# A change to a kernel

A Trainium2 kernel in raw Bass. Each change is traced through the code before it is run; then its result is given, and at the end why.

## The inputs

From the reference program:

~~~python
D_MODEL = 1024
BATCH = 1
SEQ = 256
DEPTH = 2
GRID_W = 64
CTX_LEN = 256
HEAD_DIM = 64
ROPE_BASE = 10000.0
EPS = 1e-6
NEG_INF = -1e30
ATTN_SCALE = HEAD_DIM ** -0.5
Q_BLOCK = 128
CHUNK = 128
A_GROUPS = 4
A_GROUP_DIM = 128
A_WIDTH = A_GROUPS * A_GROUP_DIM
B_HEADS = 4
B_QK_WIDTH = 2 * B_HEADS * HEAD_DIM
B_V_DIM = 2 * HEAD_DIM
B_V_WIDTH = B_HEADS * B_V_DIM
KV_START = 2 * A_WIDTH + B_QK_WIDTH
EVEN_IN = 2 * A_WIDTH + 2 * B_QK_WIDTH + B_V_WIDTH
EVEN_OUT = A_WIDTH + B_V_WIDTH
C_HEADS = 16
C_KV_HEADS = 4
C_GROUP = C_HEADS // C_KV_HEADS
WINDOW = 128
C_Q_WIDTH = C_HEADS * HEAD_DIM
C_KV_WIDTH = C_KV_HEADS * HEAD_DIM
C_IN = C_Q_WIDTH + 2 * C_KV_WIDTH
FFN_HIDDEN = ((8 * D_MODEL + 3 * 256 - 1) // (3 * 256)) * 256
N_EVEN = (DEPTH + 1) // 2
N_ODD = DEPTH // 2
CHUNK_2 = 64
SWA_HEADS = 8
SWA_KV_HEADS = 2
SWA_GROUP = SWA_HEADS // SWA_KV_HEADS
SWA_WINDOW = 128
SWA_WIN_CHUNKS = (SWA_WINDOW + CHUNK_2 - 1) // CHUNK_2
RWKV_HEADS = 4
RWKV_W_RANK = 64
def setup_inputs(seed=0):
    out = dict(first_inputs(seed))
    for name, value in second_inputs(seed + 1).items():
        if name != "x":
            out[name + "_2"] = value
    return out
def setup_inputs(seed=0):
    import zlib
    import numpy as np
    out = dict(_drawn_inputs(seed))
    spreads = {}
    factors = {'norm1_g': 4.962,
     'norm2_g': 4.889,
     'sgu_b': 2.839,
     'diff_lq1': 8.0,
     'diff_lk1': 2.965,
     'diff_lq2': 2.913,
     'diff_subln_g': 6.918,
     'odd_sink': 8.0,
     'swa_sinks_2': 8.0,
     'rwkv_w_up_2': 4.546,
     'rwkv_a0_2': 8.0,
     'rwkv_k_k_2': 6.424,
     'rwkv_k_a_2': 4.824,
     'rwkv_gn_g_2': 5.117,
     'rwkv_gn_b_2': 8.0,
     'gate_bias_2': 4.828,
     'router_b_2': 5.618}
    for name, (base, spread) in spreads.items():
        noise = np.random.default_rng([zlib.crc32(name.encode()), seed]).standard_normal(out[name].shape)
        drawn = base * np.exp(spread * noise) if base else spread * noise
        out[name] = __import__('jax').numpy.asarray(drawn.astype(out[name].dtype))
    for name, factor in factors.items():
        out[name] = (out[name] * factor).astype(out[name].dtype)
    return out
~~~

## The kernel

This version passes the check below. Parts that the changes do not touch are left out, as marked.

~~~python
from contextlib import ExitStack
from itertools import product
import numpy as np
import concourse.bass as bass
from concourse import mybir
F32 = mybir.dt.float32
F32R = mybir.dt.float32r
U32 = mybir.dt.uint32
ALU = mybir.AluOpType
ACT = mybir.ActivationFunctionType
AX_X = mybir.AxisListType.X
P = 128
D = 1024
KD = D // P
# ... lines 15 to 24 left out
TILES = [(k, rank, 1 if kind is HALF else n, kind) for k, (rank, kinds) in enumerate(ROUNDS) for n, kind in enumerate(kinds)]
HOSTED = {1: 0, 2: 1, 4: 2, 6: 3}
# ... lines 27 to 39 stand in the diff
NEG = -1e30
OUT_OF_LIST = -3e38
# ... lines 42 to 54 left out
for _l in range(2):
    PARAM_COLS += [(f"{n}_{_l}", w) for n, w in (
# ... lines 57 to 64 left out
    at, out = 0, {}
# ... lines 66 to 69 left out
PO, NPAR = offsets(PARAM_COLS)
# ... lines 71 to 77 left out
def constants():
    c = np.zeros((P, NCON), np.float32)
    def put(name, value):
        a, b = CO[name]
        c[:value.shape[0], a:b] = value.reshape(value.shape[0], -1)
    i, j = np.arange(P)[:, None], np.arange(P)[None, :]
    put("ident", (i == j).astype(np.float32))
    put("rows", (i % 32 == np.arange(8)[None, :]).astype(np.float32))
    put("mean_d", np.full((P, P), 1.0 / D, np.float32))
    put("mean_e", np.full((P, P), 1.0 / P, np.float32))
    put("blk64", (i // 64 == j // 64).astype(np.float32))
    half = j % 32 < 16
    put("rot", np.where(half & (i == j + 16), -1.0, np.where(~half & (i == j - 16), 1.0, 0.0)).astype(np.float32))
    put("dup0", ((i < 64) & (j % 64 == i)).astype(np.float32))
    put("dup1", ((i >= 64) & (j % 64 == i - 64)).astype(np.float32))
    t = np.arange(T)
    nf = HD // 4
    inv = np.float32(10000.0) ** (-np.arange(nf, dtype=np.float32) / np.float32(nf))
    ang = np.stack([(t // 64).astype(np.float32)[:, None] * inv, (t % 64).astype(np.float32)[:, None] * inv], 1)
    ang = np.broadcast_to(ang[:, :, None, :], (T, 2, 2, nf)).reshape(T, HD).T
    put("cos", np.tile(np.cos(ang), (2, 1)).astype(np.float32))
    put("sin", np.tile(np.sin(ang), (2, 1)).astype(np.float32))
    def mask(allowed, extra=0):
        m = np.zeros((P, 2, T + extra), np.float32)
        for q in range(2):
            m[:, q, :T] = np.where(allowed(q * P + i, np.arange(T)[None, :]), 0.0, NEG)
        return m
    put("band", mask(lambda q, k: np.abs(q - k) <= 128, TC))
    put("swa", mask(lambda q, k: (k // 64 <= q // 64) & (k // 64 >= q // 64 - 2)))
    put("causal", mask(lambda q, k: k <= q))
    put("chunks", mask(lambda q, k: k // 64 <= q // 64))
    put("sel8", np.broadcast_to((np.arange(8)[:, None] == np.arange(8)[None, :])[:, :, None], (8, 8, P)).astype(np.float32))
    r, c64 = i % 64, np.arange(64)[None, :]
    strict, incl = r < c64, r <= c64
    put("pairmask", np.stack([strict, incl, strict, incl], 1).astype(np.float32))
    low = (r // 2 == c64 // 2) & (r > c64)
    high = (r // 2 == c64 // 2) & (r < c64)
    put("inv0", -low.astype(np.float32))
    put("inv0t", -high.astype(np.float32))
    lev = [((r // (2 * s) == c64 // (2 * s)) & (r // s < c64 // s)) for s in (2, 4, 8, 16, 32)]
    put("levels", np.stack(lev, 1).astype(np.float32))
    put("ident64", (r == c64).astype(np.float32))
    put("segs", np.broadcast_to((t % 64 != 0).astype(np.float32), (P, T)))
    put("iota8", np.broadcast_to(np.arange(8, dtype=np.float32), (P, 8)))
    return c
# ... lines 123 to 131 stand in the diff
SWA_OPEN, FOX_OPEN = (3, 4), 4
MERGED = 8
# ... lines 134 to 138 left out
def mixer_fill():
# ... lines 140 to 144 left out
    gate(sum(SWA_OPEN) + STEPS // 2 * PAIR_FILL + sum(SWA_TAIL))
# ... lines 146 to 150 left out
    gate(FOX_OPEN + STEPS // 2 * PAIR_FILL + sum(FOX_TAIL))
# ... lines 152 to 164 left out
    assert sum(n for kind, n in order if kind == "gate") == len(PAIRS) * KD
    assert sum(n for kind, n in order if kind == "branch") == len(PAIRS)
# ... lines 167 to 169 left out
    for kind, n in mixer_fill():
# ... lines 171 to 178 left out
def stream_plan():
# ... lines 180 to 189 left out
        for kk in range(KD):
# ... lines 191 to 196 left out
        for kk in range(KD):
            for c in range(n):
                blocks.append((name, idx, kk * P, col + c * P, P))
    def ada_rows(g):
        for kk in range(KD):
            for c in range(CHUNK):
                blocks.append(("ada_w", (g // 12,), kk * P, (CHUNK * (g % 12) + c) * P, P))
# ... lines 204 to 213 left out
    for g in range(ADA_FIRST):
        ada_rows(g)
# ... lines 216 to 220 left out
    for g in range(ADA_FIRST, ADA_EVEN):
        ada_rows(g)
# ... lines 223 to 226 left out
    projections.append(len(blocks) // CHUNK)
# ... lines 228 to 235 stand in the diff
        ffn("ffn_w_in", half * FH * P, "ffn_w_in", (1,), HID + half * FH * P, "ffn_w_out", (1,), (1,), half * FH * P)
    for l in range(2):
# ... lines 238 to 242 left out
        for kk in range(KD):
# ... lines 244 to 246 left out
        for kk in range(KD):
# ... lines 248 to 250 left out
        for kind, first, count in mixer_chunks():
# ... lines 252 to 254 left out
            else:
                for i, j in PAIRS[first:first + count]:
                    tiles("w_branch_2", (l,), [j * P], BR_K[i], sum(BR_K[:i]) * P)
# ... lines 258 to 264 left out
        else:
            for e in range(EXPERTS):
# ... lines 267 to 272 left out
                for half in range(2):
                    for f in range(FH):
                        for c in range(KD // 2):
# ... lines 276 to 282 stand in the diff
        def sem(name):
            return ctx.enter_context(nc.semaphore(name))
        with ExitStack() as streaming:
            ring = streaming.enter_context(nc.sbuf_tensor("ring", [P, RING, CHUNK * P], F32))
            WH = streaming.enter_context(nc.sbuf_tensor("WH", [P, SPLIT, CHUNK * P], F32R))
            WL = streaming.enter_context(nc.sbuf_tensor("WL", [P, SPLIT, CHUNK * P], F32R))
        with ExitStack() as weighing:
            weighing.enter_context(nc.sbuf_tensor("under_slots", [P, (RING + 2 * SPLIT) * CHUNK * P], F32))
            YEH = weighing.enter_context(nc.sbuf_tensor("YEH", [P, 2, D], F32R))
            YEL = weighing.enter_context(nc.sbuf_tensor("YEL", [P, 2, D], F32R))
        with ExitStack() as late:
            late.enter_context(nc.sbuf_tensor("under_late", [P, (RING + 2 * SPLIT) * CHUNK * P + KD * TT + NPAR + CO["rot"][0]], F32))
# ... lines 295 to 297 left out
        with ExitStack() as rounding:
            rounding.enter_context(nc.sbuf_tensor("under_rounded", [P, (RING + 2 * SPLIT) * CHUNK * P], F32))
            XR = rounding.enter_context(nc.sbuf_tensor("XR", [P, KD, TT], F32R))
        with ExitStack() as spare:
            spare.enter_context(nc.sbuf_tensor("under_x_low_more", [P, (RING + 2 * SPLIT) * CHUNK * P + KD * TT + X_MORE_AT], F32))
            X_LOW_MORE = spare.enter_context(nc.sbuf_tensor("X_LOW_MORE", [P, KD - X_LOW_TILES, T], F32R))
        with ExitStack() as second:
            second.enter_context(nc.sbuf_tensor("under_x_low", [P, (RING + 2 * SPLIT) * CHUNK * P + KD * TT + NPAR + X_LOW_AT], F32))
            X_LOW = second.enter_context(nc.sbuf_tensor("X_LOW", [P, X_LOW_TILES, T], F32R))
        slots = sb("slots", RING + 2 * SPLIT, CHUNK * P)
        X = sb("X", KD, TT)
        par = sb("par", NPAR)
        con = sb("con", NCON)
# ... lines 311 to 315 left out
        with ExitStack() as feed_forward:
            def ffb(name, *shape, dt=F32):
                return feed_forward.enter_context(nc.sbuf_tensor(name, [P, *shape], dt))
# ... lines 319 to 322 left out
        with ExitStack() as projecting:
            PH = projecting.enter_context(nc.sbuf_tensor("PH", [P, KD, TT], F32R))
            projecting.enter_context(nc.sbuf_tensor("gap0", [P, 4096], F32))
# ... lines 326 to 328 left out
        with ExitStack() as routing:
            def rtb(name, *shape, dt=F32):
                return routing.enter_context(nc.sbuf_tensor(name, [P, *shape], dt))
# ... lines 332 to 349 left out
        with ExitStack() as ending:
            ending.enter_context(nc.sbuf_tensor("under_tokens", [P, 2 * KD * TT], F32))
# ... lines 352 to 356 left out
        EARLY_HI, EARLY_LO = (buffer[:, :, NARROW:NARROW + T + 2] for buffer in (AH, AL))
# ... lines 358 to 367 stand in the diff
            return bank[7][:, 96:96 + T] if n < 6 else bank[n - 6][:, 0:T]
        MEAN = bank[7]
        def pr(name, a=0, b=None):
            lo, hi = PO[name]
            return par[:, lo + a:(hi if b is None else lo + b)]
# ... lines 373 to 375 left out
        def view(at, *shape):
            n = int(np.prod(shape))
            assert at + n <= SCR
            v = S[:, at:at + n]
            if len(shape) == 2:
                v = v.rearrange("p (a b) -> p a b", a=shape[0])
            if len(shape) == 3:
                v = v.rearrange("p (a b c) -> p a b c", a=shape[0], b=shape[1])
            return v
        def small(at, n):
            return smalls[:, at:at + n]
# ... lines 387 to 413 left out
        mx, nm, sm, es, rc, r2 = (small(4 * n, 4) for n in range(6))
        nsink = small(24, 32)
# ... lines 416 to 421 stand in the diff
        VT = view(14336, 4, TT)
        ST6 = view(AT, 16, 6)
        MV2 = view(AT + 96, 16, 2)
# ... lines 425 to 431 stand in the diff
            return K1[:, j, :] if j < 2 else Q1[:, j - 2, :]
# ... lines 433 to 488 left out
        def place(i, t):
            _, rank, side, _ = TILES[i]
# ... lines 491 to 506 left out
        w_loaded = [sem(f"w_loaded{i}") for i in range(RING)]
        w_taken, w_read = sem("w_taken"), sem("w_read")
        n_square_sum = sem("norm_square_sum")
        piece_moved = [sem(f"piece_moved{i}") for i in range(max(PREP_SLOTS + SPLIT, PAIR_SLOTS))]
        pair_hi, pair_taken, pair_begun = sem("pair_hi"), sem("pair_taken"), sem("pair_begun")
        pair_read = sem("pair_read")
# ... lines 513 to 518 stand in the diff
        act_tmp = sem("act_tmp")
        silu_c = sem("silu_c")
        ada_row, ada_copied = sem("ada_row"), sem("ada_copied")
        ada_done, rows_clear = sem("ada_done"), sem("rows_clear")
# ... lines 523 to 538 left out
        diff_sq, diff_mean, diff_root = sem("diff_sq"), sem("diff_mean"), sem("diff_root")
# ... lines 540 to 577 left out
        def units_odd():
            us = []
            for hp, qt, par in product(range(8), range(2), range(2)):
                h, b, kv = 2 * hp + par, par * HD, hp // 2
                us.append(unit(Q1[b:b + HD, hp, qt * P:(qt + 1) * P], KD1[b:b + HD, kv, :], TT,
                               cn("band", qt * TT, (qt + 1) * TT), h,
                               [V1[:, t, kv * HD:(kv + 1) * HD] for t in range(4)],
                               CAT1[:, hp, qt * P:(qt + 1) * P], half=b))
            return us
        def units_second(l):
# ... lines 588 to 600 left out
            for hp, qt, par in product(range(2), range(2), range(2)):
                b, nk = par * HD, (qt + 1) * P
# ... lines 603 to 606 left out
        def turned_out(kind, s, nk):
            if kind == "odd":
                return bank[4 + s % 2][:, 0:nk]
            return bank[4][:, 0:nk] if kind == "even" else bank[4][:, s % 2 * T:s % 2 * T + nk]
        def turned_in(kind, s, nk):
            if kind == "odd":
                return ET4[:, s % 4, 0:nk]
            slot = ET[:, s // 2 % 2, :]
            return slot[:, 0:nk] if kind == "even" else slot[:, s % 2 * T:s % 2 * T + nk]
        def pv_bank(kind):
            return bank[6 if kind == "odd" else 5]
# ... lines 618 to 624 left out
        block = ctx.enter_context(nc.Block())
        @block.sync
        def _(sp):
            def slot_left(n):
                if whole(n):
# ... lines 630 to 635 stand in the diff
                if g >= PREP_SLOTS:
                    sp.wait_ge(piece_moved[g % PREP_SLOTS], 48 * (g // PREP_SLOTS))
                sp.dma_start(prep_low(g), stream[GATES_OF_ALL[g]]).then_inc(piece_moved[g % PREP_SLOTS], 16)
            def gate_stored(g):
                sp.wait_ge(prep_lo, g + 1)
                sp.dma_start(high_parts[g], prep_high(g)).then_inc(piece_moved[g % PREP_SLOTS], 16)
                sp.dma_start(low_parts[g], prep_low(g)).then_inc(piece_moved[g % PREP_SLOTS], 16)
            def gate_parts(g):
                s = split_index(GATES_OF_ALL[g])
                if g % len(GATE_AT[0]) == 0:
                    for i in range(PREP_SLOTS):
                        sp.wait_ge(piece_moved[i], 48 * preps_in(i, PREP_ENDS[1 + g // len(GATE_AT[0])]))
                sp.wait_ge(split_begun, s - SPLIT + 2)
                sp.dma_start(WH[:, s % SPLIT, :].bitcast(F32), high_parts[g]).then_inc(piece_moved[PREP_SLOTS + s % SPLIT], 16)
                sp.dma_start(WL[:, s % SPLIT, :].bitcast(F32), low_parts[g]).then_inc(piece_moved[PREP_SLOTS + s % SPLIT], 16)
            first_par, first_con = slice(0, FIRST_PAR), slice(0, FIRST_CON)
            sp.dma_start(par[:, first_par], params[:, first_par]).then_inc(cond_in, 16)
            for s in range(RING):
                sp.dma_start(ring[:, s, :], stream[s]).then_inc(w_loaded[s], 16)
                if s == 0:
                    sp.dma_start(con[:, first_con], consts[:, first_con]).then_inc(first_in, 16)
                if s == 7:
                    sp.dma_start(X[:, :, :], xin).then_inc(x_in, 16)
            for n in range(RING, CHUNKS):
                if n == PROJ_START[0] + RING:
                    sp.dma_start(par[:, FIRST_PAR:], params[:, FIRST_PAR:]).then_inc(tables_in, 16)
                    sp.dma_start(con[:, FIRST_CON:], consts[:, FIRST_CON:]).then_inc(tables_in, 16)
                if gate_chunk(n):
                    gate_parts(gates_before(n))
# ... lines 665 to 670 stand in the diff
                    gate_stored(g)
            def half_left(p):
                k, r = divmod(p, TILE_PAIRS)
                i = next(i for i, _, kind in sides(k) if kind is HALF)
                if r in UNIT_AT:
                    sp.wait_ge(e_unit, unit_count(k, UNIT_AT[r], i))
                elif r == TILE_PAIRS - 1:
                    sp.wait_ge(e_down, down_count(k, 1, i))
                else:
                    sp.wait_ge(pair_read, half_read(p))
            for p in range(TILE_PAIRS * EXPERTS):
                s = pair_slot(p)
                if p >= PAIR_SLOTS:
                    left = p - PAIR_SLOTS
                    if left // TILE_PAIRS in split_rounds():
                        sp.wait_ge(pair_taken, split_pair(left) + 1)
                    if HALF in kinds_of(left):
                        half_left(left)
                elif s < RING:
                    for at in (s, s + 1):
                        slot_left(CHUNKS - 1 - (CHUNKS - 1 - at) % RING)
                else:
                    sp.wait_ge(n_mean, 3)
                if p == 0:
                    sp.wait_ge(ranked, 1)
                k, r = divmod(p, TILE_PAIRS)
# ... lines 697 to 701 left out
                if k == 1 and r == 0:
                    sp.dma_start(LAST[:, :, :], final_rows).then_inc(last_in, 16)
                sp.dma_start(pair(p), experts[bass.ds(which * TILE_PAIRS + r, 1)]).then_inc(piece_moved[p % PAIR_SLOTS], 16)
            for t in range(2):
                for half in range(2):
                    sp.wait_ge(z_out, 2 * t + half + 1)
                    cols = slice(half * 512, (half + 1) * 512)
                    sp.dma_start(out[t, :, cols], ZO[:, t, cols]).then_inc(out_done, 16)
            sp.wait_ge(out_done, 16 * 4)
        @block.tensor
        def _(pe):
# ... lines 713 to 877 left out
            def whole_end():
                st["free"] += 1
            def ada_quad(rows, g, h):
                lo, hi = next(b for b in ADA_BATCHES if b[0] <= g < b[1])
                gi, last = g - lo, g == hi - 1
                for q in range(4):
                    kk = 4 * h + q
                    weight(st["n"])
                    w = ring[:, (st["n"] // CHUNK) % RING, :]
                    at = 8 * kk + 6 - 2 * gi
                    ins = pe.matmul(rows[32 * q:32 * q + 8, :], cs[:, at:at + 8], w, start=gi == 0 and h == 0,
                                    stop=last and h == 1)
                    if kk < KD - 1 or not last:
                        read_signal(ins)
# ... lines 892 to 897 stand in the diff
                pe.wait_ge(ada_copied, b + 1)
                at, n = ada_col(lo), hi - lo
                columns = ADA[:, at:at + 8 * n].rearrange("p (g c i) -> p g c i", g=n, c=CHUNK)
                for c in range(CHUNK):
                    ins = pe.matmul(columns[:, :, c, :], row[:, c * P:(c + 1) * P],
# ... lines 903 to 909 stand in the diff
                b = unit_begin()
# ... lines 911 to 919 left out
            def idle_products(ni, place):
# ... lines 921 to 924 left out
                for _ in range(IDLE[ni][place]):
# ... lines 926 to 955 left out
            def attention(us, kind, early, late=None):
                pairs, per = len(us) // 2, 2 if kind == "odd" else 1
                a0, t0, g0 = st["a"], st["t"], st["g"]
                def scores(p):
# ... lines 960 to 966 left out
                    for s in (2 * p, 2 * p + 1):
                        u, b = us[s], bank[s % 4]
                        if u["bias"] is not None:
# ... lines 970 to 973 left out
                                                sel8[0:4, h, :], start=False, stop=kt == qt)
# ... lines 975 to 983 stand in the diff
                            if p >= 2:
                                pe.wait_ge(at_tv, t0 + p - 1)
                        for s in (2 * p - 2, 2 * p - 1):
# ... lines 987 to 989 left out
                            if kind == "odd":
# ... lines 991 to 996 left out
                            if kind == "odd":
                                ins.then_inc(at_t, 1)
                        if kind != "odd":
# ... lines 1000 to 1044 left out
            def branches(n):
                for p in range(st["p"], st["p"] + n):
# ... lines 1047 to 1049 left out
                    if at == 0:
                        pe.wait_ge(w_loaded[chunk % RING], 16 * ring_loads(chunk))
# ... lines 1052 to 1247 left out
            def expert_round(k):
                hosted = HOSTED.get(k)
                for r in range(TILE_PAIRS):
                    p = TILE_PAIRS * k + r
                    q = min(r // 4, UNITS - 1)
                    if r == 0:
# ... lines 1254 to 1259 left out
                        if HALF in ROUNDS[k][1]:
                            pe.wait_ge(e_xb, sum(HALF in kinds for _, kinds in ROUNDS[:k + 1]))
# ... lines 1262 to 1278 left out
                    else:
                        pe.wait_ge(piece_moved[p % PAIR_SLOTS], moves_before_pairs(p % PAIR_SLOTS) + 16 * (p // PAIR_SLOTS + 1))
# ... lines 1281 to 1305 left out
            def experts():
# ... lines 1307 to 1313 left out
            def ffn_part(tt, ni=None, early=None):
# ... lines 1315 to 1319 left out
                for f in range(FH):
                    if f >= 2 if early is None else f >= EARLY_TILES // 2:
                        for half in range(2):
                            split_tile(unit_begin()[:, 0:tt], lambda kk: ah[:, kk, 0:tt], lambda kk: al[:, kk, 0:tt], KD,
                                       fresh=early is not None and f == EARLY_TILES // 2 and half == 0)
# ... lines 1325 to 1329 left out
            def ffn(count, tt, ni, early=None):
                skip_to_chunk()
                for n in range(count):
                    ffn_part(tt, ni=ni if n == count - 1 else None, early=early if n == 0 else None)
                    st["h"] += FH
                st["alo"] += KD
            pe.wait_ge(silu_c, 1)
            pe.wait_ge(first_in, 16)
            pe.wait_ge(rows_clear, 2)
            for g in range(ADA_FIRST):
                ada_quad(ROWS_EVEN, g, 0)
                ada_quad(ROWS_EVEN, g, 1)
# ... lines 1342 to 1344 left out
            ada_turn(ROWM)
            whole_end()
            projection_group(TT, TT, TT, TT)
            pe.wait_ge(tables_in, 32)
            for j in range(GROUP, 12):
                projection(TT)
# ... lines 1351 to 1356 stand in the diff
                b = unit_begin()
# ... lines 1358 to 1361 left out
            def ada_slot(t):
                b, r = divmod(t, 12)
                if r == 1 and b or t == 35:
                    if t > DIFF_SLOTS[0]:
                        pe.wait_ge(diff_root, sum(d < t for d in DIFF_SLOTS))
# ... lines 1367 to 1390 stand in the diff
                    pe.wait_ge(diff_root, n)
                pe.matmul(DIFF(n), cn("mean_e"), SQM[:, n // 2, n % 2 * T:(n % 2 + 1) * T],
                          start=True, stop=True).then_inc(diff_mean, 1)
            attention(units_even(), "even", ada_early, ada_late)
            whole_end()
# ... lines 1396 to 1407 left out
            ready_wait()
# ... lines 1409 to 1419 stand in the diff
                early_group(4 + 2 * l)
# ... lines 1421 to 1435 left out
                attention(units_second(l)[:STEPS], "second", lambda p: gates(PAIR_FILL if p < STEPS // 2 else SWA_TAIL[p - STEPS // 2]))
# ... lines 1437 to 1446 left out
                attention(units_second(l)[STEPS:], "second", lambda p: gates(PAIR_FILL if p < STEPS // 2 else FOX_TAIL[p - STEPS // 2]))
# ... lines 1448 to 1579 left out
        def _(act):
# ... lines 1581 to 1583 left out
            def copy_rows(rows, row):
                act.wait_ge(ada_row, st["ada"] + 1)
                f(row[:, :], rows[:, :], ACT.Copy).then_inc(ada_copied, 1)
                st["ada"] += 1
# ... lines 1588 to 1662 left out
            def attention(us, kind, gates_at=None):
                pairs, per = len(us) // 2, 2 if kind == "odd" else 1
                a0, t0, g0 = st["a"], st["t"], st["g"]
                def turned_copy(s):
                    p = s // 2
                    act.wait_ge(at_t, t0 + (s + 1 if kind == "odd" else p + 1))
# ... lines 1669 to 1677 left out
                for s in range(len(us)):
                    u, a, p = us[s], a0 + s, s // 2
                    act.wait_ge(at_m, a + 1)
                    if s >= 4:
                        if us[s - 4]["last"]:
                            act.wait_ge(at_t, t0 + (s - 3 if kind == "odd" else p - 1))
# ... lines 1684 to 1689 left out
                        ins = f(es[:, c], SINK(u["sink"]), ACT.Exp, bias=nm[:, c])
                    ins.then_inc(at_e, 1)
# ... lines 1692 to 1699 stand in the diff
                        gates(gates_at[0], 1)
                    if kind == "even":
                        if s == 3:
                            f(PH[:, 0:4, :], CAT0[:, 0:4, :], ACT.Copy).then_inc(a_hi, 1)
                        if s % 12 == 11:
                            copy_rows(ROWS_EVEN, ROWM)
                        if s % 4 == 0 and s >= 8:
                            diff_square((s - 8) // 4)
                        if s in DIFF_SLOTS:
                            diff_sqrt(DIFF_SLOTS.index(s))
                        if s % 4 == 0 and s >= 12:
                            diff_high((s - 12) // 4)
# ... lines 1712 to 1719 stand in the diff
                    gates(gates_at[0], 1)
# ... lines 1721 to 1729 left out
            def diff_sqrt(n):
                h, cols = diff_part(n)
                act.wait_ge(diff_mean, n + 1)
                f(SQM[:, 4 + h, cols], DIFF(n), ACT.Sqrt, bias=pr("eps6")).then_inc(diff_root, 1)
# ... lines 1734 to 1747 left out
            def high_to(upto):
                while st["c"] < min(upto, CHUNKS):
                    c, s = st["c"], split_index(st["c"])
                    act.wait_ge(w_loaded[c % RING], 16 * ring_loads(c))
                    if s >= SPLIT:
                        act.wait_ge(split_begun, s - SPLIT + 2)
                    f(WH[:, s % SPLIT, :], ring[:, c % RING, :], ACT.Copy).then_inc(w_hi, 1)
# ... lines 1755 to 1765 left out
            def ffn_part(c0, tt, last, between, early):
                u0 = st["u"]
                for q in range(FH):
# ... lines 1769 to 1772 left out
                    if early and q < EARLY_TILES // 2:
                        act.wait_ge(early_gate, st["early"] + q + 1)
# ... lines 1775 to 1781 left out
                    if early and q < EARLY_TILES // 2:
                        act.wait_ge(early_hidden, st["early"] + q + 1)
# ... lines 1784 to 1799 left out
            def pairs_to(upto):
                while st["pair"] < upto:
                    s = st["pair"]
                    p = pair_of(s)
                    act.wait_ge(piece_moved[p % PAIR_SLOTS], moves_before_pairs(p % PAIR_SLOTS) + 16 * (p // PAIR_SLOTS + 1))
# ... lines 1805 to 1878 left out
            def experts():
# ... lines 1880 to 1890 left out
            f(cs[:, 6:6 + 8 * KD].rearrange("p (k i) -> p k i", i=8)[:, :, 0:2], pr("cvec").rearrange("p (k i) -> p k i", i=2),
              ACT.Silu).then_inc(silu_c, 1)
# ... lines 1893 to 1943 left out
            for l in range(2):
# ... lines 1945 to 1989 left out
                if l == 0:
                    st["u"] = UB[l]["ffn"]
                    tail = ffn(4, 2, T, between, early=True)
                    parts_stored(2)
                else:
# ... lines 1995 to 2000 stand in the diff
            st = dict(u=0, a=0, g=0, tmp=0, chain=0, c=0, h=0, p=0, pair=0)
            def link(ins):
                st["chain"] += 1
                ins.then_inc(dve_chain, 1)
                dve.wait_ge(dve_chain, st["chain"])
# ... lines 2006 to 2016 left out
            def mark(semaphore, before=None):
# ... lines 2018 to 2021 left out
                V.memset(small(140 + slot, 1), 0.0).then_inc(semaphore, 1)
# ... lines 2023 to 2190 left out
            def diff_norm(n):
                h, cols = n // 2, slice(n % 2 * T, (n % 2 + 1) * T)
                dve.wait_ge(diff_root, n + 1)
# ... lines 2194 to 2202 left out
            def attention(us, kind):
# ... lines 2204 to 2258 left out
            def branches(l, n):
                for p in range(st["p"], st["p"] + n):
# ... lines 2261 to 2263 left out
                    if i == 0:
                        free(V.scalar_tensor_tensor(ACC[:, j, :], kept, 1.0, b, ALU.add, ALU.mult))
                        V.memset(small(161 + KD * l + j, 1), 0.0).then_inc(gate_used, 1)
# ... lines 2267 to 2520 left out
            def experts():
# ... lines 2522 to 2613 left out
            def modulation(l, lo, hi):
                n = 2 * (hi - lo)
                at = ada_col(12 * l)
                src = ADA[:, at + 2 * lo:at + 2 * hi].rearrange("p (j s) -> p j s", s=2)
                bias = pr(f"ada_b{l}", lo, hi).unsqueeze(2).broadcast_to([P, hi - lo, 2])
                link(V.tensor_tensor(mod[:, l, lo:hi, :], src, bias, ALU.add))
            def gains(l, n, name):
                g = pr(f"{name}{l}").unsqueeze(2).broadcast_to([P, KD, 2])
                return V.scalar_tensor_tensor(modg[:, 2 * l + n, :, :], mod[:, l, 24 * n + 8:24 * n + 16, :], 1.0, g,
                                              ALU.add, ALU.mult)
            V.memset(cs, 0.0).then_inc(rows_clear, 1)
            V.memset(ROWS_EVEN[:, :], 0.0).then_inc(rows_clear, 1)
# ... lines 2626 to 2631 left out
            def first_gains():
                dve.wait_ge(ada_done, 1)
# ... lines 2634 to 2687 left out
            attention(units_even(), "even")
# ... lines 2689 to 2696 left out
            dve.wait_ge(ada_done, 2)
            modulation(0, 16, 48)
            link(gains(0, 1, "n2g"))
            projections(1, [(X[:, j, :], grouped(j), lambda d, b, j=j: residual_parts(j, b, TT, lambda j, s: mod[:, 0, 16 + j, s:s + 1]))
                            for j in range(KD)], 16 + AHEAD, 1, TT)
            settled()
# ... lines 2703 to 2708 stand in the diff
            link(V.tensor_scalar(nsink[:, 0:16], pr("odd_sink"), -1.0, None, ALU.mult))
            low_to(PROJ_START[2] + KD + AHEAD)
# ... lines 2711 to 2716 left out
            settled()
# ... lines 2718 to 2732 stand in the diff
            settled()
            early_norm(3, lambda j, s: modg[:, 3, j, s:s + 1], lambda j, s: mod[:, 1, 24 + j, s:s + 1], AHN, ALN,
                       FFN_START[2] + AHEAD, early_hidden_tiles(range(2)))
            ffn(2, 2, T, 4, lambda j, s: mod[:, 1, 40 + j, s:s + 1], early=3)
# ... lines 2737 to 2739 left out
            for l in range(2):
# ... lines 2741 to 2964 left out
                if l == 0:
                    ffn(4, 2, T, 6, None, first=ALPHA, early=5)
                    settled()
                else:
                    experts()
# ... lines 2970 to 2975 stand in the diff
    u += 10 + 4 + 10 + 4 + KD + 2 * UNITS_FFN
    out = {}
    for l in range(2):
        u += 23 + 6 + 4
        out[l] = {"index": u}
# ... lines 2981 to 2993 left out
def spread_before(ni):
    return sum(TT // P if n < 3 else T // P for n in range(1, ni))
# ... lines 2996 to 3005 left out
FFN_START, PROJ_START = stream_plan()[1:]
# ... lines 3007 to 3013 stand in the diff
             for _l in range(2)]
BRANCH_PAIRS = [_x for _x in mixer_chunks() if _x[0] == "branch"]
# ... lines 3016 to 3018 left out
assert sum(count for _, _, count, _, _ in PREP_PLACES) == len(GATES_OF_ALL)
PREP_ENDS = [sum(count for _, _, count, _, _ in PREP_PLACES[:n + 1]) for n in range(len(PREP_PLACES))]
def preps_of(c):
    for n, (first, chunks, count, _, _) in enumerate(PREP_PLACES):
# ... lines 3023 to 3026 left out
def preps_fetched(n):
    return [g for first, chunks, _, ahead, _ in PREP_PLACES if first <= n - ahead < first + chunks for g in preps_of(n - ahead)]
# ... lines 3029 to 3035 left out
def ring_loads(c):
    return sum(n not in GATES_OF_ALL for n in range(c % RING, c + 1, RING))
def ring_before(n):
    return next(c for c in range(n - RING, -1, -RING) if c not in GATES_OF_ALL)
# ... lines 3040 to 3047 left out
def branch_place(l, p):
    n = next(n for n, (_, first, count) in enumerate(BRANCH_PAIRS) if first <= p < first + count)
    _, first, count = BRANCH_PAIRS[n]
# ... lines 3051 to 3066 left out
    return sum(tiles_of(n) for n in range(k))
# ... lines 3068 to 3107 left out
    at = TILE_PAIRS * rounds.index(k)
# ... lines 3109 to 3123 left out
def kernel(**inputs):
# ... lines 3125 to 3129 left out
    stream = np.zeros((chunks, P, CHUNK * P), np.float32)
# ... lines 3131 to 3144 left out
    par = np.zeros((P, NPAR), np.float32)
    def put(name, v):
        lo, hi = PO[name]
# ... lines 3148 to 3154 left out
    cv = np.stack([cols(a["c"][0]), cols(a["c_ctx"])], -1)
    put("cvec", cv.reshape(P, -1))
    for l in range(2):
        put(f"ada_b{l}", cols(a["ada_b"][l]))
        put(f"n1g{l}", cols(a["norm1_g"][l]))
        put(f"n2g{l}", cols(a["norm2_g"][l]))
# ... lines 3161 to 3168 left out
    for l in range(2):
        put(f"sinks_{l}", a["swa_sinks_2"][l][None])
        for n, k in (("mu", "rwkv_mu_2"), ("w0", "rwkv_w0_2"), ("a0", "rwkv_a0_2"), ("kk", "rwkv_k_k_2"),
                     ("ka", "rwkv_k_a_2"), ("rk", "rwkv_r_k_2"), ("gng", "rwkv_gn_g_2"), ("gnb", "rwkv_gn_b_2"),
                     ("gate_b", "gate_bias_2")):
            put(f"{n}_{l}", cols(a[k][l]))
# ... lines 3175 to 3177 left out
        lo, hi = PO[f"fbias_{l}"]
        par[0:4, lo:hi] = a["fox_f_bias_2"][l][:, None]
        put(f"wa_up_{l}", np.concatenate([a["rwkv_w_up_2"][l], a["rwkv_a_up_2"][l]], 0))
        put(f"g_up_{l}", a["rwkv_g_up_2"][l])
# ... lines 3182 to 3188 stand in the diff
    out = nc.dram_tensor("out", (2, P, D), F32, kind="ExternalOutput").ap()
    build(nc, *aps, out)
    r = run(nc, [arrays], core_ids=[0])
    y = r.results[0]["out"]
    return np.ascontiguousarray(y.reshape(1, T, D))
~~~

## The check

Each version is built for the chip and then run in the instruction-level simulator with its race detector on. The run must end, and the outputs must be finite and agree with the reference within bounds. A version can fail by a data race, a semaphore race, a deadlock, NaN or inf, wrong values, a read of memory that it has not written, or a refusal by the build. The simulator fills memory that was never written with NaN and refuses most reads of bytes that still belong to an earlier tile.

## Change 1, to the kernel above

~~~diff
--- before.py
+++ after.py
@@ -27,13 +27,13 @@
 H = P // 2
 UNITS = 6
 TILE_PAIRS = 33
-PAIR_SLOTS = 14
+PAIR_SLOTS = 12
 PAIR_SPLIT = 4
 PAIRS_AHEAD = 3
 GATHERS = ((0, 2), (2, 2), (4, 2), (6, 1))
 TOKEN_ROUNDS = 2
 CHUNK = 4
-RING = 17
+RING = 13
 SPLIT = 6
 AHEAD = 4
 BANKS = 6
@@ -123,9 +123,12 @@
 GROUP = 4
 ADA_GROUPS = 24
 ADA_FIRST = 4
-ADA_BATCHES = ((0, 4), (4, 8), (8, 12), (12, 16), (16, 20), (20, 24))
+ADA_BATCHES = ((0, 4), (4, 8), (8, 12), (12, 16))
+SIDE_GROUPS, SIDE_STAGE, SIDE_SUMS = ADA_GROUPS - 16, 3, 4
+SIDE_CHUNKS, SIDE_STEPS = KD * SIDE_GROUPS, 2 * KD - 1
+SIDE_SUM_AT = (2, 8, 16, 24, 32)
 ADA_EVEN = 16
-ADA_SLOTS = (2, 3, 4, 5, 6, 7, 8, 9)
+ADA_SLOTS = (0, 1, 2, 4, 5, 6, 8, 9, 13, 14, 15, 16, 18, 19, 20, 21, 25, 26, 27, 28, 30, 31, 32, 33)
 DIFF_SLOTS = (9, 13, 17, 21, 25, 29)
 PAIRS = [(i, j) for i in (0, 2, 3, 1) for j in range(KD)]
 PAIR_FILL, SWA_TAIL, FOX_TAIL = 4, (5, 4), (6, 6)
@@ -228,8 +231,6 @@
     group([("odd_w_qkv", (0,), j * P) for j in (8, 9, 0, 1)])
     tiles("odd_w_qkv", (0,), [j * P for j in range(2, 8)])
     wide("odd_w_qkv", (0,), 1280, 2)
-    for g in range(ADA_EVEN, ADA_GROUPS):
-        ada_rows(g)
     projections.append(len(blocks) // CHUNK)
     outward("odd_w_out", (0,))
     for half in range(2):
@@ -276,7 +277,7 @@
                             blocks.append(("exp_w2_2", (0, e), f * P, half * 512 + c * P, P))
     pad()
     return blocks, starts, projections
-def build(nc, stream, experts, params, consts, xin, final_rows, out):
+def build(nc, stream, side, experts, params, consts, xin, final_rows, out):
     with ExitStack() as ctx:
         def sb(name, *shape, dt=F32):
             return ctx.enter_context(nc.sbuf_tensor(name, [P, *shape], dt))
@@ -358,10 +359,11 @@
         SHIFT_COL, GAIN_COL = T, T + 1
         A = sb("A", KD, TT)
         S = sb("S", SCR)
+        side_slots = sb("side_slots", SIDE_STAGE + SIDE_SUMS, CHUNK * P)
         bank = [ctx.enter_context(nc.psum_tensor(f"bank{i}", [P, 512], F32)) for i in range(8)]
         NORM, ADA = bank[6], bank[7]
         FIRST_NORM = bank[5]
-        ROWS_EVEN, ROWS_ODD = bank[6], bank[7]
+        ROWS_EVEN = bank[6]
         def ada_col(g):
             return (96 + T if g >= 12 else 0) + 2 * CHUNK * (g % 12)
         def DIFF(n):
@@ -416,6 +418,13 @@
         lam = small(60, 8)
         cs = small(177, 8 * KD + 6)
         token_root = small(252, 4)
+        side_ones = small(270, 2)
+        def side_stage(m):
+            return side_slots[:, m % SIDE_STAGE, :]
+        def side_total(i):
+            return side_slots[:, SIDE_STAGE + i % SIDE_SUMS, :]
+        def side_steps(m):
+            return SIDE_STEPS * (m // KD) + 2 * (m % KD) + 2
         shifts_of = small(256, 2 * EARLY_TILES)
         Q0, K0, U0, VG, VV = (view(2048 * n, 4, TT) for n in range(5))
         CAT0 = view(10240, KD, TT)
@@ -425,7 +434,7 @@
         VRS = view(AT + 128, 16)
         RT1 = view(AT + 1024, 2, T)
         ROWM = view(AT + 4096, CHUNK * P)
-        ET4, ROWM1 = view(12288, 4, 512), view(14336, CHUNK * P)
+        ET4 = view(12288, 4, 512)
         Q1, K1, KD1, V1 = view(0, KD, T), view(2048, 2, TT), view(3072, 4, TT), view(5120, 4, T)
         CAT1 = view(10240, KD, T)
         def kq_tile(j):
@@ -513,6 +522,8 @@
         cond_in, first_in, x_in, tables_in = sem("cond_in"), sem("first_in"), sem("x_in"), sem("tables_in")
         a_lo = sem("a_lo")
         gemm_done, gemm_free = sem("gemm_done"), sem("gemm_free")
+        side_in = [sem(f"side_in{i}") for i in range(SIDE_STAGE)]
+        side_step, side_used = sem("side_step"), sem("side_used")
         w_hi, split_begun = sem("w_hi"), sem("split_begun")
         h_hi, h_lo = sem("h_hi"), sem("h_lo")
         a_hi = sem("a_hi")
@@ -630,6 +641,10 @@
                     sp.wait_ge(w_read, read_count(n) + 1)
                 else:
                     sp.wait_ge(w_taken, split_index(n) - gates_before(n) + 1)
+            def side_fetched(m):
+                if m >= SIDE_STAGE:
+                    sp.wait_ge(side_step, side_steps(m - SIDE_STAGE))
+                sp.dma_start(side_stage(m), side[m]).then_inc(side_in[m % SIDE_STAGE], 16)
             def gate_fetched(g):
                 if g in (0, PREP_ENDS[0], PREP_ENDS[1]):
                     sp.wait_ge(h_hi, PREP_PLACES[(0, PREP_ENDS[0], PREP_ENDS[1]).index(g)][4])
@@ -665,6 +680,8 @@
                 else:
                     slot_left(ring_before(n))
                     sp.dma_start(ring[:, n % RING, :], stream[n]).then_inc(w_loaded[n % RING], 16)
+                for m in sides_fetched(n):
+                    side_fetched(m)
                 for g in preps_fetched(n):
                     gate_fetched(g)
                 for g in preps_of(n - PREP_STORES):
@@ -892,6 +909,13 @@
                     else:
                         ins.then_inc(ada_row, 1)
                     st["n"] += CHUNK
+            def side_columns(i):
+                pe.wait_ge(side_step, 1 + SIDE_STEPS * (i + 1))
+                at = ada_col(ADA_EVEN + i)
+                for c in range(CHUNK):
+                    ins = pe.matmul(ADA[:, at + 2 * c:at + 2 * c + 2], side_total(i)[:, c * P:(c + 1) * P], side_ones,
+                                    start=True, stop=True)
+                ins.then_inc(side_used, 1)
             def ada_turn(row):
                 b = st["ada"]
                 lo, hi = ADA_BATCHES[b]
@@ -903,7 +927,7 @@
                                     cn("rows", 0, 2 * n).rearrange("p (g i) -> p g i", g=n), start=True, stop=True)
                     if c == 0:
                         read_signal(ins)
-                if hi in (ADA_FIRST, ADA_EVEN, ADA_GROUPS):
+                if hi in (ADA_FIRST, ADA_EVEN):
                     ins.then_inc(ada_done, 1)
                 st["ada"] += 1
             def small_unit(pairs, tt, m=P):
@@ -975,9 +999,9 @@
                             ins.then_inc(at_s, 1)
                 scores(0)
                 for p in range(pairs + 2):
+                    early(p)
                     if p + 1 < pairs:
                         scores(p + 1)
-                    early(p)
                     if 1 <= p <= pairs:
                         if kind != "odd":
                             pe.wait_ge(at_n, a0 + 2 * p)
@@ -1351,6 +1375,8 @@
                 pe.wait_ge(gemm_free, tile_unit(j - GROUP) + 1)
                 dup_unit(cn("rot"), (Q0 if j < 8 else K0)[:, j % 4, 0:T], T)
             split_tok_tiles(4, 4)
+            for i in range(3):
+                side_columns(i)
             split_tok_tiles(4, 4)
             pe.wait_ge(v_normed, 1)
             for t in range(4):
@@ -1367,24 +1393,17 @@
                     ada_turn(ROWM)
                 if t in DIFF_SLOTS:
                     diff_square_mean(DIFF_SLOTS.index(t))
-                if r in ADA_SLOTS:
-                    n = ADA_SLOTS.index(r)
-                    ada_quad(ROWS_EVEN, ADA_FIRST + CHUNK * b + n // 2, n % 2)
+                if t in ADA_SLOTS:
+                    n = ADA_SLOTS.index(t)
+                    ada_quad(ROWS_EVEN, ADA_FIRST + n // 2, n % 2)
+                if t in SIDE_SUM_AT:
+                    if t > DIFF_SLOTS[0]:
+                        pe.wait_ge(diff_root, sum(d < t for d in DIFF_SLOTS))
+                    side_columns(3 + SIDE_SUM_AT.index(t))
             def ada_early(p):
                 ada_slot(2 * p)
             def ada_late(p):
                 ada_slot(2 * p + 1)
-            def ada_odd(t):
-                i = t // 2
-                if t % 2 != i // 8 or i >= 16:
-                    return
-                if i == 8:
-                    pe.wait_ge(ada_copied, len(ADA_BATCHES) - 1)
-                ada_quad(ROWS_ODD, ADA_EVEN + i // 2, i % 2)
-            def ada_odd_early(p):
-                ada_odd(2 * p)
-            def ada_odd_late(p):
-                ada_odd(2 * p + 1)
             def diff_square_mean(n):
                 pe.wait_ge(diff_sq, n + 1)
                 if 0 < n < 6:
@@ -1409,11 +1428,7 @@
             for kv in range(4):
                 dup_unit(cn(f"dup{kv % 2}"), K1[:, kv // 2, :], TT)
             ready_wait()
-            attention(units_odd(), "odd", ada_odd_early, ada_odd_late)
-            pe.wait_ge(ada_copied, len(ADA_BATCHES))
-            ada_turn(ROWM)
-            ada_turn(ROWM1)
-            whole_end()
+            attention(units_odd(), "odd", lambda p: None)
             out_projection(CH1, CLN, T, 3)
             ffn(2, T, 4, early=3)
             for l in range(2):
@@ -1692,8 +1707,6 @@
                     if kind == "odd":
                         if s >= 2:
                             turned_copy(s - 2)
-                        if s == 15:
-                            copy_rows(ROWS_ODD, ROWM)
                     elif s >= 2 and s % 2:
                         turned_copy(s - 2)
                     if gates_at is not None and s % 2 and p in gates_at[1]:
@@ -1712,8 +1725,6 @@
                 if kind == "odd":
                     turned_copy(len(us) - 2)
                 turned_copy(len(us) - 1)
-                if kind == "odd":
-                    copy_rows(ROWS_ODD, ROWM1)
                 if kind == "even":
                     copy_rows(ROWS_EVEN, ROWM)
                 if gates_at is not None and pairs in gates_at[1]:
@@ -1995,6 +2006,26 @@
                     experts()
                     return
                 early_norm(6, PHN, lambda j, s: pr("ln2b_0", j, j + 1), pr("eps5"), **tail)
+        @block.gpsimd
+        def _(pool):
+            G = nc.gpsimd
+            G.memset(side_ones, 1.0).then_inc(side_step, 1)
+            pool.wait_ge(silu_c, 1)
+            steps = 1
+            for m in range(SIDE_CHUNKS):
+                i, kk = divmod(m, KD)
+                w, c, total = side_stage(m), cs[:, 6 + 8 * kk:7 + 8 * kk], side_total(i)
+                pool.wait_ge(side_in[m % SIDE_STAGE], 16 * (m // SIDE_STAGE + 1))
+                if kk == 0 and i >= SIDE_SUMS:
+                    pool.wait_ge(side_used, i - SIDE_SUMS + 1)
+                if kk == 0:
+                    G.tensor_scalar(total, w, c, None, ALU.mult).then_inc(side_step, 1)
+                    steps += 1
+                else:
+                    G.tensor_scalar(w, w, c, None, ALU.mult).then_inc(side_step, 1)
+                    pool.wait_ge(side_step, steps + 1)
+                    G.tensor_tensor(total, total, w, ALU.add).then_inc(side_step, 1)
+                    steps += 2
         @block.vector
         def _(dve):
             V = nc.vector
@@ -2703,6 +2734,9 @@
             norm(1, TT, lambda j, s: modg[:, 1, j, s:s + 1], lambda j, s: mod[:, 0, 24 + j, s:s + 1], AH, AL)
             modulation(1, 0, 16)
             gains(1, 0, "n1g")
+            dve.wait_ge(side_used, SIDE_GROUPS)
+            modulation(1, 16, 48)
+            gains(1, 1, "n2g")
             ffn(0, 2, TT, 2, lambda j, s: mod[:, 0, 40 + j, s:s + 1])
             settled()
             norm(2, TT, lambda j, s: modg[:, 2, j, s:s + 1], lambda j, s: mod[:, 1, j, s:s + 1], PH, PL)
@@ -2718,15 +2752,11 @@
             go()
             copy_units([V1[:, t, :] for t in range(4)])
             copy_units([KD1[:, kv, :] for kv in range(4)])
-            link(V.memset(ROWS_ODD[:, :], 0.0))
             settled()
             go()
             attention(units_odd(), "odd")
             st["c"] = PROJ_START[3]
             low_to(PROJ_START[3] + AHEAD)
-            dve.wait_ge(ada_done, 3)
-            modulation(1, 16, 48)
-            gains(1, 1, "n2g")
             input_low(CH1, CLN, CAT1, 9)
             projections(3, [(X[:, j, 0:T], grouped(j), lambda d, b, j=j: residual_parts(j, b, T, lambda j, s: mod[:, 1, 16 + j, s:s + 1]))
                             for j in range(KD)], 16 + AHEAD, 3, T)
@@ -2970,6 +3000,11 @@
                     return
                 early_norm(6, lambda j, s: pr("ln2g_0", j, j + 1), lambda j, s: pr("ln2b_0", j, j + 1), PHN, PLN,
                            PROJ_START[6] + AHEAD, early_hidden_tiles(range(2)), [SQ_[:, j, :] for j in range(GROUP)])
+def sides_fetched(n):
+    at = n - PROJ_START[0] - RING
+    if 0 <= at < 40:
+        return (at,)
+    return (40 + (at - 40) // 3,) if 40 <= at < 40 + 3 * (SIDE_CHUNKS - 40) and (at - 40) % 3 == 0 else ()
 IDLE = {1: (4, 1, 5), 2: (4, 1, 5), 7: (2, 1, 0)}
 def _unit_bases():
     u = 20 + 8 + 4 + KD + 2 * UNITS_FFN
@@ -3007,7 +3042,7 @@
 FIRST_EXPERT = FFN_START[6]
 CHUNKS = FIRST_EXPERT
 IN_CHUNKS = 54
-WHOLE = [(0, PROJ_START[0]), (PROJ_START[0] + 40, PROJ_START[1]), (PROJ_START[2] + 24, PROJ_START[3])]
+WHOLE = [(0, PROJ_START[0]), (PROJ_START[0] + 40, PROJ_START[1])]
 GATE_AT = [[PROJ_START[4 + 2 * _l] + IN_CHUNKS + _n for _n, _x in enumerate(mixer_chunks()) if _x[0] == "gate"]
            for _l in range(2)]
 BRANCH_AT = [[PROJ_START[4 + 2 * _l] + IN_CHUNKS + _n for _n, _x in enumerate(mixer_chunks()) if _x[0] == "branch"]
@@ -3182,7 +3217,9 @@
     xin = np.concatenate([a["x"][0], a["ctx"][0]], 0).T.reshape(KD, P, TT).transpose(1, 0, 2)
     rows = np.stack([a["ln_g_2"][1, 1], a["ln_b_2"][1, 1]])[None]
     experts = stream[FIRST_EXPERT:].reshape(-1, 2, P, CHUNK * P).transpose(0, 2, 1, 3).reshape(-1, P, 2 * CHUNK * P)
-    arrays = {"stream": stream[:FIRST_EXPERT], "experts": np.ascontiguousarray(experts), "params": par, "consts": constants(), "xin": np.ascontiguousarray(xin),
+    side = np.stack([a["ada_w"][1][kk * P:(kk + 1) * P, (c + 4) * CHUNK * P:(c + 5) * CHUNK * P]
+                     for c in range(SIDE_GROUPS) for kk in range(KD)])
+    arrays = {"stream": stream[:FIRST_EXPERT], "side": side, "experts": np.ascontiguousarray(experts), "params": par, "consts": constants(), "xin": np.ascontiguousarray(xin),
               "final_rows": np.ascontiguousarray(np.broadcast_to(rows, (P, 2, D)))}
     nc = bacc.Bacc("TRN2", target_bir_lowering=False, num_devices=1, dynamic_dma_scratch_size=1024)
     aps = [nc.dram_tensor(k, v.shape, F32, kind="ExternalInput").ap() for k, v in arrays.items()]
~~~

### Trace

1. The hunks in order:
- Constants: PAIR_SLOTS 14→12, RING 17→13.
- ADA_BATCHES loses two batches. SIDE_* constants are new, and ADA_SLOTS becomes a list over t.
- Groups 16..23 leave the weight stream; `build` takes `side`.
- `side_slots` (7×512 fp32) is new; ROWS_ODD and ROWM1 go.
- `side_ones` takes smalls 270..271, with new index helpers.
- Semaphores `side_in[3]`, `side_step` and `side_used` are new.
- SP: `side_fetched`. PE: `side_columns` into bank 7, `early(p)` moved before `scores(p+1)`, new slot tests, odd ada code removed.
- ACT: two odd `copy_rows` removed. Pool: a new block.
- DVE: modulation(1,16,48) moves before FFN 0; a memset and the ada_done 3 wait go.
- `sides_fetched`, WHOLE and host array `side` change.

2. Slots. Before, RING+2·SPLIT = 29 slots held 14 pairs; now 25 hold 12. `piece_moved` is sized from the constants, and `ring_loads` and `ring_before` use RING. SP waits `ranked` at p == 0 before any pair DMA. The overlays in `weighing`, `late`, `rounding`, `spare` and `second` carry (RING+2·SPLIT), so they shift with `slots`.

3. Space. The ring gives back 4×2048 = 8192 bytes and `side_slots` takes 7×2048 = 14336, a net growth of 6144 bytes per partition. Several allocations are left out, so the total cannot be formed. The width of `smalls` and EARLY_TILES are also left out: `shifts_of` starts at 256 and stays clear of 270 if EARLY_TILES is at most 7. `early_hidden_tiles(range(2))` suggests a smaller number, but it is not printed.

4. Pool counts. The memset brings side_step to 1. m=0: tensor_scalar gives 2. m=1: scale gives 3, wait 3, add gives 4. m=2: scale 5, wait 5, add 6. m=7 ends at 16. `side_steps`: m=0→2, m=1→4, m=7→16, m=8→17, m=63→15·7+14+2=121. `side_columns(0)` waits 1+15=16, the last waits 121. All agree. Does an add read a product or total before it lands? The wait `steps + 1` covers the scale and every earlier Pool instruction. The Trainium skill warns that consecutive Pool instructions are no barrier between cores; here each core also handles its own partitions, and the wait stands in between.

5. Staging. The DMA for m=3 refills stage 0 after side_step ≥ 2, when m=0 has been read. m=4 waits 4, after the add has read the stage. Each stage has its own `side_in`, one DMA in flight, and waits of 16, 32 and so on. Total buffer i=4 reuses slot 0 after side_used ≥ 1; i=7 waits 4. `cs` is ready through silu_c, and `side_ones` through side_step ≥ 16. Both Pool operations use SBUF fp32 only, `tensor_scalar` with a [P,1] scalar, which is legal for the engine.

6. Values. `cs` column 6+8kk is conditioning 0 of tile kk. Host chunk m takes rows of kk and columns (i+4)·512 of layer 1, which is group 16+i. Matmul by ones sums the partitions and writes the same value in both s columns. Is s=1 then wrong for the context? Layer 1 indices 16..47 are applied in projections(3, T), early_norm(3) and FFN 2 at width T, the gates with `X[:, j, 0:T]` as target; the context half is not carried on there. So s=0 alone matters.

7. Bank 7 columns. ada_col(16+i) = 352+8(4+i) = 384..440, ending at 448. modulation(1,16,48) reads 352+32 = 384 to 448: they match. DIFF takes 96..351 and the other groups 0..95 and 352..383. Every matmul there is start and stop in one, so clearing written-bits harms no open sum. norm(1) runs before the read, but the passing code already read 352..383 after that norm, so a write over the tail would have to spare exactly those columns; the body of norm is left out.

8. Bank 7 collisions. ACT reads DIFF(n) at the sqrt. side_columns at t=16 waits diff_root 2 (slots 9, 13), t=24 waits 4, t=32 waits 6; t=2 and t=8 precede the first DIFF write at t=9. DVE's read waits side_used 8, the last PE side write. first_gains had to finish before the projections that precede side_columns(0).

9. ADA_SLOTS has 24 entries for groups 4..15, two halves each. Batches end at t=9, 21, 33; ACT copies at s=11, 23 and the end; turns run at t=13, 25, 35. At t=13 `ada_turn` comes first and waits ada_copied, so group 8's start write into bank 6 follows the copy.

10. SP blocking, offsets from PROJ_START[0]. Side m is fetched at +13+m, for m≥40 at +53+3(m−40); the last is at +122. Quads consume chunks +40..+135. side_columns(2) needs m=23 at +36, which needs ring chunk +23 free: the first 12 tiles use 24 chunks. Side 3 (t=2) needs m=31 at +44, waiting on chunk +31. m=35 at +48 waits for m=32, which needs side_used 1: given before the last token tiles. Side 5 (t=16) needs m=47 at +74, slot of +61; PE has read to +87. Side 6 (t=24) needs +98, slot of +85; read to +103. Side 7 (t=32) needs +122, slot of +109; read to +131. The batch-end chunks +71 and +103 are signalled at t=13 and t=25, before sides 6 and 7. m=59 at +110 needs side_used 4, given at t=2. No cycle.

11. Moving `early` before scores(p+1). For even, the only early waits are side ones: t=16 needs ACT's s=13 while scores reach unit 17 and turns reach 13; t=24 needs s=21 against 25; t=32 needs s=29 against 31. For "second", gates(p) now precede scores(p+1). ACT's gate comes after pair p's exps, and those scores are already issued. DVE's attention body is left out; the printed lines show no wait of gates on later scores.

12. Removed odd code. The third WHOLE range, the third `whole_end`, both ACT copies, both turns, the ROWS_ODD memset and the ada_done 3 wait go together. ada_done now reaches 2, and the printed waits ask 1 and 2. DVE keeps `st["c"] = PROJ_START[3]`, which now lies 24 chunks after PROJ_START[2], the 12 projection tiles.

13. Weighing. No printed fault remains. The riskiest new access is the bank 7 write by side_columns beside ACT's DIFF reads, closed by `pe.wait_ge(diff_root, sum(d < t for d in DIFF_SLOTS))`; Pool's chain closes by its counts. What could still fail is the unseen space total, or the unseen DVE order in the second attentions. The forecast is a pass.

Verdict before the run: it passes the check (chance of passing: 75 in 100).

### Result

The version passed the check. It also gave the right result on a Trainium2 chip.

## Why change 1 passed

A near version failed with a data race:

~~~text
PsumBankConflict: PSUM bank conflict (core 0): Activation READ(bank7) and the earlier PE WRITE(bank7) both use PSUM bank 7, partitions 0-31, and nothing orders them: the earlier instruction is PE instruction #662 and engine Activation is only synchronized with PE instructions through #651.
Prior Instruction I-5850 :  PE Matmult out=[dt.float32@bank7_set+428:[[512, 128], [1, 2]]] in=[dt.float32@smalls_set+270:[[304, 128], [1, 2]], dt.float32@side_slots_set+2304:[[3584, 128], [1, 128]]] start_tensor_calc=True stop_tensor_calc=True tile_size=(128, 128) tile_position=(0, 0) 
[cut]
~~~

From that version to this one:

~~~diff
--- before.py
+++ after.py
@@ -127,5 +127,5 @@
 SIDE_GROUPS, SIDE_STAGE, SIDE_SUMS = ADA_GROUPS - 16, 3, 4
 SIDE_CHUNKS, SIDE_STEPS = KD * SIDE_GROUPS, 2 * KD - 1
-SIDE_SUM_AT = (2, 4, 14, 24, 32)
+SIDE_SUM_AT = (2, 8, 16, 24, 32)
 ADA_EVEN = 16
 ADA_SLOTS = (0, 1, 2, 4, 5, 6, 8, 9, 13, 14, 15, 16, 18, 19, 20, 21, 25, 26, 27, 28, 30, 31, 32, 33)
@@ -1398,4 +1398,6 @@
                     ada_quad(ROWS_EVEN, ADA_FIRST + n // 2, n % 2)
                 if t in SIDE_SUM_AT:
+                    if t > DIFF_SLOTS[0]:
+                        pe.wait_ge(diff_root, sum(d < t for d in DIFF_SLOTS))
                     side_columns(3 + SIDE_SUM_AT.index(t))
             def ada_early(p):
~~~

The easiest break is in PSUM bank 7. `DIFF(n)` for n below 6 is `bank[7][:, 96:96 + T]`, which ACT reads in `diff_sqrt`. `side_columns` has PE write columns 384 to 447 of the same bank. Different columns give no protection: the Trainium skill's PSUM page says two engines collide on one bank and quadrant even at disjoint columns.

The near version shows the unguarded case. The message's write at bank 7 +428 is 384 + 8·5 + 2·2, so i = 5, c = 2. The input offset 2304 agrees: slot 3 + 5 % 4 = 4, and 4·512 + 256. Sum 5 is `SIDE_SUM_AT` index 2, slot t = 14 there, one slot after `DIFF_SLOTS` entry 13. PE had signalled `diff_mean` and went on to write bank 7, ordered with nothing, while ACT's read was due. The ACT read is likely `diff_sqrt(1)`; the message names only the engine and bank.

Here sum 5 runs at t = 16 after `pe.wait_ge(diff_root, sum(d < t for d in DIFF_SLOTS))`, which asks for 2; t = 24 asks for 4 and t = 32 for 6. Slots 2 and 8 precede the first `DIFF` write, at t = 9. The next `DIFF` write after t = 16, at t = 17, follows on PE itself, and ACT reads it only after `diff_mean`.

The trace in hindsight. The forecast was right. Step 8 decided it: the diff_root counts 2, 4 and 6 recount correctly, and slots 2 and 8 do precede t = 9.

Step 11 is false in "For even, the only early waits are side ones": even t in `ADA_SLOTS`, such as 0, 2 and 4, also run `ada_quad`, which calls `weight(st["n"])`; its body is left out, but `ada_quad` reads the ring with no printed wait, so the wait for the chunk's load must be there. Step 10 omits sum 4 at t = 8: its last chunk, m = 39, is fetched at +52, once the ring slot of chunk +39 is free, and PE reads that chunk before the attention, so nothing breaks.

Steps 3 (space and smalls width), 7 (norm's body), 8 (first_gains) and 11 (DVE's attention) rested on left-out lines. The pass settles that the build fits and that these orders hold in the run.

To carry over. When a change adds PE writes to a PSUM bank that another engine reads at other columns, check for each added write that the earlier reads of that bank are waited for, slot by slot.
